# A change to a kernel

A Trainium2 kernel in Tile for eight cores. Each change is traced through the code before it is run; then its result is given, and at the end why.

## The inputs

From the reference program:

~~~python
D_MODEL = 1024
BATCH = 1
SEQ = 1024
DEPTH = 1
N_META = 16
CHUNK = 64
HG_HEADS = 4
HG_DK = 128
HG_DV = 128
GDN_HEADS = 4
GDN_DK = 128
GDN_DV = 128
CONV_W = 4
HG_WIDTH = HG_HEADS * HG_DK
GDN_WIDTH = GDN_HEADS * GDN_DV
D_MIX = HG_WIDTH + GDN_WIDTH
IN_COLS = 4 * HG_WIDTH + 4 * GDN_WIDTH + 2 * GDN_HEADS
EPS = 1e-6
kernel_name = "hymba_hgrn2_gated_deltanet_layer"
_drawn_inputs = setup_float32
def setup_float32(seed: int = 0) -> dict:
    key = jax.random.key(0)
    ks = jax.random.split(key, 14)
    f32 = jnp.float32
    x = jax.random.normal(ks[0], (BATCH, SEQ, D_MODEL), f32)
    meta_tokens = jax.random.normal(ks[1], (N_META, D_MODEL), f32)
    norm_w = 1.0 + 0.02 * jax.random.normal(ks[2], (DEPTH, D_MODEL), f32)
    w_in = jax.random.normal(ks[3], (DEPTH, D_MODEL, IN_COLS), f32) * D_MODEL ** -0.5
    conv_w = jax.random.normal(ks[4], (DEPTH, CONV_W, 3 * GDN_WIDTH), f32) * CONV_W ** -0.5
    hg_lb_logits = 0.5 * jax.random.normal(ks[5], (DEPTH + 1, HG_WIDTH), f32)
    hg_norm_w = 1.0 + 0.02 * jax.random.normal(ks[6], (DEPTH, HG_DV), f32)
    gdn_A_log = jnp.log(jax.random.uniform(ks[7], (DEPTH, GDN_HEADS), f32, 1.0, 16.0))
    dt = jnp.exp(jax.random.uniform(ks[8], (DEPTH, GDN_HEADS), f32, jnp.log(0.001), jnp.log(0.1)))
    gdn_dt_bias = dt + jnp.log(-jnp.expm1(-dt))
    gdn_norm_w = 1.0 + 0.02 * jax.random.normal(ks[9], (DEPTH, GDN_DV), f32)
    w_out = jax.random.normal(ks[10], (DEPTH, D_MIX, D_MODEL), f32) * D_MIX ** -0.5
    final_norm_w = 1.0 + 0.02 * jax.random.normal(ks[11], (D_MODEL,), f32)
    return {"x": x, "meta_tokens": meta_tokens, "norm_w": norm_w, "w_in": w_in, "conv_w": conv_w,
            "hg_lb_logits": hg_lb_logits, "hg_norm_w": hg_norm_w, "gdn_A_log": gdn_A_log,
            "gdn_dt_bias": gdn_dt_bias, "gdn_norm_w": gdn_norm_w, "w_out": w_out,
            "final_norm_w": final_norm_w}
def setup_float32(seed=0):
    import zlib
    import numpy as np
    out = dict(_drawn_inputs(seed))
    spreads = {}
    factors = {'norm_w': 3.43, 'hg_norm_w': 7.387, 'gdn_norm_w': 7.229, 'final_norm_w': 2.829}
    for name, (base, spread) in spreads.items():
        noise = np.random.default_rng([zlib.crc32(name.encode()), seed]).standard_normal(out[name].shape)
        drawn = base * np.exp(spread * noise) if base else spread * noise
        out[name] = __import__('jax').numpy.asarray(drawn.astype(out[name].dtype))
    for name, factor in factors.items():
        out[name] = (out[name] * factor).astype(out[name].dtype)
    return out
def setup_inputs():
    return {k: jnp.asarray(v).astype(jnp.bfloat16) for k, v in setup_float32(0).items()}
~~~

## The kernel

This version passes the check below. Parts that the changes do not touch are left out, as marked.

~~~python
import numpy as np
from concourse import mybir, bass
from concourse.libnrt import PhysicalAddress, get_dma_mask_from_physical, logical_to_physical_core_id
ACT = mybir.ActivationFunctionType
ALU = mybir.AluOpType
BF = mybir.dt.bfloat16
F32 = mybir.dt.float32
U16 = mybir.dt.uint16
NEG = -30000.0
SET_SILU = "silu_and_others"
SET_LNEXP = "natural_log_exp_and_others"
T = 528
NT = 264
EPS = 1e-6
def input_shard_spec():
    return {}
def _rank_target(arm, rank):
    l = arm.logical
    t = logical_to_physical_core_id(l - l % 8 + rank, arm.node_id_4)
    pa = PhysicalAddress.from_phys(t, node_id=arm.node_id_4)
    return pa.pnc, pa.rid, get_dma_mask_from_physical(arm.pa.phys, t)
def _consts():
# ... lines 23 to 54 left out
def kernel(tc, ins, outs):
    with tc.manual_schedule():
        _kernel(tc, ins, outs)
def _kernel(tc, ins, outs):
    nc = tc.nc
    out = outs[0]
    V, S, G, PE, SP = nc.vector, nc.scalar, nc.gpsimd, nc.tensor, nc.sync
# ... lines 62 to 66 left out
    with ExitStack() as es:
# ... lines 68 to 71 left out
        def sb(name, shape, dt=BF):
            return P1.tile(shape, dt, name=name)
        def psbig(name):
            return psP.tile([128, 2, 512], F32, name=name, tag="big")
        def ps(name, shape=(128, 512), dt=F32):
            return psM.tile(list(shape), dt, name=name, tag="m")
        cw = cb_np.shape[1]
        CB = sb("CB", [128, cw])
        CF = sb("CF", [128, 24], F32)
        def C(k):
            o, n = off[k]
            return CB[:, o:o + n]
        ident = C("ident")
# ... lines 85 to 97 left out
        S.dma_start(out=CB[:, 0:n0], in_=cb_d[:, 0:n0])
        S.dma_start(out=xp[16:32, :], in_=x[0, 496:512, :])
# ... lines 100 to 106 left out
        wraw = {}
        def load_w(name, base, t=None):
            if t is None:
                t = sb("w_" + name, [128, 8, 128])
            wraw[name] = t
            SP.dma_start(out=t[:, :, 0:128], in_=w_in[0, :, bass.ds(j128 + base, 128)].rearrange("(k p) c -> p k c", p=128))
        def load_x(i):
            SP.dma_start(out=xt[i][:], in_=x[0, bass.ds(half * 512 + 128 * i, 128), :])
# ... lines 115 to 151 left out
        AT = sb("AT", [128, 4, 128])
        gout = sb("gout", [128, 7, 1024])
        LV = (1, 2, 4, 8, 16, 32, 64)
        Zt = {b: sb("Z%d" % b, [128, 4, 128]) for b in LV}
# ... lines 156 to 162 left out
        def eps_rsqrt(o, ssq, n, parts):
            t = P2.tile([128, 1], F32, name="rs_t", tag="rs_t")
            S.activation(t[0:parts], ssq, ACT.Ln, scale=1.0 / n, bias=epst[0:parts])
            S.activation(o, t[0:parts], ACT.Exp, scale=-0.5)
# ... lines 167 to 170 left out
        def conv_diag(nm, eng):
            g = {"gq": 0, "gk": 1, "gv": 2}[nm]
            for tap in range(4):
                c = 3 * tap + g
                eng.tensor_scalar(dg[nm, tap][:], ident, cvw[:, c:c + 1], 1.0, op0=ALU.mult, op1=ALU.mult)
# ... lines 176 to 181 left out
        RB = sb("RB", [128, T], F32)
# ... lines 183 to 185 left out
        def x_sq(i):
            xx, n = (xp, 32) if i == 0 else (xt[i - 1], 128)
            S.activation(scrA[0:n], xx[:], ACT.Square, accum_out=ssq[0:n, i:i + 1])
        def x_rs(a, b):
            t = P2.tile([128, 5], F32, name="rs_x", tag="rs_x")
            S.activation(t[:, a:b], ssq[:, a:b], ACT.Ln, scale=1.0 / 1024, bias=epst[:])
            S.activation(rs[:, a:b], t[:, a:b], ACT.Exp, scale=-0.5)
        def x_split(a, b):
            V.tensor_copy(rsb[:, 0, a:b], rs[:, a:b])
            V.tensor_tensor(rsb[:, 1, a:b], rs[:, a:b], rsb[:, 0, a:b], op=ALU.subtract)
        def x_rb(h):
            p = rbp[h] = ps("rb%d" % h)
            parts = [(0, 0, 32, selm[:]), (16, 1, 128, ident), (144, 2, 128, ident[:, 0:120])] if h == 0 else \
                [(0, 2, 128, ident[:, 120:128]), (8, 3, 128, ident), (136, 4, 128, ident)]
            for o, c, k, r in parts:
                n = r.shape[-1]
                for i in range(2):
                    PE.matmul(p[:, o:o + n], lhsT=rsb[0:k, i, c:c + 1].to_broadcast([k, 128]), rhs=r, start=(i == 0), stop=(i == 1), skip_group_check=True)
            if h == 0:
                for i in range(2):
                    PE.matmul(p[0:16, 300:301], lhsT=selm[:], rhs=rsb[0:32, i, 0:1], start=(i == 0), stop=(i == 1), skip_group_check=True)
        def x_rbc(h):
            S.copy(RB[:, h * NT:(h + 1) * NT], rbp[h][:, 0:NT])
            if h == 0:
                S.copy(rst[0:16, 4:5], rbp[0][0:16, 300:301])
        def x_tr(i):
            if i < 4:
                pt = ps("pt%d" % i, (128, 8, 128), BF)
                for k in range(8):
                    PE.transpose(pt[:, k, :], xt[i][:, k * 128:(k + 1) * 128], ident)
            else:
                pt = ps("ptp", (128, 8, 16), F32)
                for k in range(8):
                    PE.matmul(pt[:, k, :], lhsT=xp[0:32, k * 128:(k + 1) * 128], rhs=selm[:], start=True, stop=True)
            uts[i] = pt
        def x_ev(i):
            o, n = (16 + 128 * i, 128) if i < 4 else (0, 16)
            V.tensor_tensor(uT[:, :, o:o + n], uts[i][:], nwb[:].unsqueeze(2).to_broadcast([128, 8, n]), op=ALU.mult)
        def proj_half(w, p, h):
            for k in range(8):
                PE.matmul(p, lhsT=w[:, k, 0:128], rhs=uT[:, k, h * NT:(h + 1) * NT], start=(k == 0), stop=(k == 7))
        pjs = {}
        def proj_raw_pe(nm, h):
            pjs[nm, h] = ps("pj_%s%d" % (nm, h), (128, NT))
            proj_half(wraw[nm], pjs[nm, h][:], h)
        def raw_evac(nm, h):
            V.tensor_tensor(raw[nm][:, 3 + h * NT:3 + (h + 1) * NT], pjs[nm, h][:], RB[:, h * NT:(h + 1) * NT], op=ALU.mult)
        def proj_raw(nm, h):
            proj_raw_pe(nm, h)
            raw_evac(nm, h)
        cvT = {nm: sb(nm + "T", [128, T]) for nm in ("gk", "gq", "gv")}
        def conv_half(nm, h):
            pcv = ps("cv_%s%d" % (nm, h), (128, NT))
            for tap in range(4):
                PE.matmul(pcv[:], lhsT=dg[nm, tap][:], rhs=raw[nm][:, h * NT + tap:h * NT + tap + NT], start=(tap == 0), stop=(tap == 3))
            S.activation(cvT[nm][:, h * NT:(h + 1) * NT], pcv[:], ACT.Silu)
        def warm(n):
            pw_ = ps("pwarm")
            for _ in range(n):
                PE.matmul(pw_[:], lhsT=wz[:, 0:128], rhs=wz[:], start=True, stop=True)
# ... lines 246 to 304 left out
        for b in LV:
            G.memset(Zt[b][:], 0.0)
        G.memset(AT[:], 0.0)
        SP.dma_start(out=xr[0:64, :], in_=x[0, bass.ds(pid * 64, 64), :])
        SP.dma_start(out=xr[64:128, :], in_=x[0, bass.ds(pid * 64 + 512, 64), :])
        SP.dma_start(out=fnw[:], in_=ins["final_norm_w"][:].unsqueeze(0).to_broadcast([128, 1024]))
        chunks = [(16 + 128 * c, 128) for c in range(4)] + [(0, 16)]
        kT, qT, vgT = cvT["gk"], cvT["gq"], cvT["gv"]
        sqk = sb("sqk", [128, T])
        sqq = sb("sqq", [128, T])
        V.tensor_tensor(sqk[:], kT[:], kT[:], op=ALU.mult)
        V.tensor_tensor(sqq[:], qT[:], qT[:], op=ALU.mult)
        S.preload_act_table_set(SET_LNEXP)
# ... lines 318 to 322 left out
        for c in (4, 0, 1, 2, 3):
            o, n = chunks[c]
            bnk, col = (c // 2, 130 * (c % 2)) if c < 4 else (0, 260)
            for k in range(8):
                PE.matmul(pv[0:n, bnk, col:col + 130], lhsT=uT[:, k, o:o + n], rhs=wvab[:, k, :], start=(k == 0), stop=(k == 7))
        pst = ps("pst")
        for c, (o, n) in enumerate(chunks):
            PE.matmul(pst[0:n, c:c + 1], lhsT=sqk[:, o:o + n], rhs=C("ones")[:, 0:1], start=True, stop=True)
            PE.matmul(pst[0:n, 5 + c:6 + c], lhsT=sqq[:, o:o + n], rhs=C("ones")[:, 0:1], start=True, stop=True)
        PE.matmul(pst[0:16, 16:32], lhsT=kT[:, 0:16], rhs=kT[:, 0:16], start=True, stop=True)
        aexp = sb("aexp", [128, 4], F32)
        e1 = sb("e1", [128, 2, 5], F32)
        l1 = sb("l1", [128, 2, 5], F32)
        lnr = sb("lnr", [128, 10], F32)
        lf = sb("lf", [128, T], F32)
        S.activation(aexp[:], ald[:, 0, :], ACT.Exp)
        S.activation(lbt[:, 1:2], lbt[:, 0:1], ACT.Exp)
        S.activation(lbt[:, 2:3], lbt[:, 1:2], ACT.Ln, bias=1.0)
        naex = sb("naex", [128, 5], F32)
        V.tensor_scalar(naex[:], aexp[:, bass.ds(jv, 1)].to_broadcast([128, 5]), -1.0, None, op0=ALU.mult)
        V.tensor_scalar(naex[:, 4:5], naex[:, 4:5], m16, None, op0=ALU.mult)
        dtm = sb("dtm", [128, 2, 1], F32)
        V.memset(dtm[:], 0.0)
        V.tensor_copy(dtm[:, 0, :], ald[:, 1, bass.ds(jv, 1)])
        YI = [psbig("Y0"), None]
        vh = sb("vh", [128, 5, 128])
        def act1(o, i, fn, **k3):
            def go():
                S.activation(o, i, fn, **k3)
            return go
        f_e = act1(fE[:], fE[:], ACT.Exp)
        f_l = act1(fE[:], fE[:], ACT.Ln, bias=1.0)
        def conv_gv(h):
            pcv = ps("cv_gv%d" % h, (128, NT))
            for tap in range(4):
                PE.matmul(pcv[:], lhsT=dg["gv", tap][:], rhs=raw["gv"][:, h * NT + tap:h * NT + tap + NT], start=(tap == 0), stop=(tap == 3))
            return [lambda: V.tensor_scalar(gvS[:, h * NT:(h + 1) * NT], pcv[:], -43.0, None, op0=ALU.max)]
        def proj_unit(nm, h):
            p = ps("pj_%s%d" % (nm, h), (128, NT))
            proj_half(wraw[nm], p[:], h)
            return p
        for c in range(2):
            PE.matmul(YI[0][:, c, 0:128], lhsT=kT[:, chunks[c][0]:chunks[c][0] + 128], rhs=kT[:, chunks[c][0]:chunks[c][0] + 128], start=True, stop=True)
        pf0 = proj_unit("f", 0)
        pf1 = proj_unit("f", 1)
        proj_raw_pe("gv", 0)
        pvm = pv[:, :, 0:260].rearrange("p b (c n) -> p b c n", n=130)
        for c in (4, 0, 1, 2, 3):
            if c < 4:
                S.activation(vh[:, c, :], pvm[:, c // 2, c % 2, 0:128], ACT.Copy, scale=rst[:, c:c + 1])
            else:
                S.activation(vh[0:16, 4, :], pv[0:16, 0, 260:388], ACT.Copy, scale=rst[0:16, 4:5])
        for c in range(5):
            n = chunks[c][1]
            src = pvm[:, c // 2, c % 2, 128:130] if c < 4 else pv[0:16, 0, 388:390]
            V.scalar_tensor_tensor(adt[0:n, :, c:c + 1].rearrange("p a c -> p (a c)"), src, rst[0:n, c:c + 1], dtm[0:n, :, 0], op0=ALU.mult, op1=ALU.add)
        nab = sb("nab", [128, 2, 5], F32)
        V.scalar_tensor_tensor(nab[:], adt[:], -1.0, adt[:], op0=ALU.mult, op1=ALU.min)
        S.activation(e1[:], nab[:], ACT.Exp)
        S.activation(l1[:], e1[:], ACT.Ln, bias=1.0)
        V.tensor_scalar(st[:, 0:4], pst[:, 0:4], EPS, None, op0=ALU.add)
        V.tensor_scalar(st[0:16, 4:5], pst[0:16, 4:5], EPS, None, op0=ALU.add)
        V.tensor_scalar(st[:, 5:9], pst[:, 5:9], EPS, 128.0, op0=ALU.add, op1=ALU.mult)
        V.tensor_scalar(st[0:16, 9:10], pst[0:16, 9:10], EPS, 128.0, op0=ALU.add, op1=ALU.mult)
# ... lines 387 to 401 left out
        V.tensor_tensor(fE[:, NT:T], pf1[:], RB[:, NT:T], op=ALU.mult)
        V.tensor_scalar(lbt[:, 3:4], lbt[:, 2:3], -1.0, None, op0=ALU.mult)
        for i in range(2):
            PE.matmul(pst[:, 32:37], lhsT=C("tri"), rhs=gzs[:, i, :], start=(i == 0), stop=(i == 1))
        for i in range(2):
            PE.matmul(pst[:, 37:42], lhsT=C("ones"), rhs=gzs[:, i, :], start=(i == 0), stop=(i == 1))
        proj_raw_pe("gv", 1)
        YI[1] = psbig("Y1")
        for c in range(2, 4):
            PE.matmul(YI[1][:, c - 2, 0:128], lhsT=kT[:, chunks[c][0]:chunks[c][0] + 128], rhs=kT[:, chunks[c][0]:chunks[c][0] + 128], start=True, stop=True)
        gam, gl = pst[:, 32:37], pst[:, 37:42]
        spl = sb("spl", [128, 2, 3, 5])
        V.scalar_tensor_tensor(wsk, lnr[:, 0:5], -0.5, gam, op0=ALU.mult, op1=ALU.subtract)
        V.tensor_tensor(bst, bst, gam, op=ALU.add)
        V.scalar_tensor_tensor(wtq, lnr[:, 5:10], -0.5, gam, op0=ALU.mult, op1=ALU.add)
        V.tensor_copy(spl[:, 0, 0:1, :], exin[:, 1:2, :])
        V.tensor_copy(spl[:, 0, 1:3, :], exin[:, 4:6, :])
        V.tensor_tensor(spl[:, 1, 0:1, :], exin[:, 1:2, :], spl[:, 0, 0:1, :], op=ALU.subtract)
        V.tensor_tensor(spl[:, 1, 1:3, :], exin[:, 4:6, :], spl[:, 0, 1:3, :], op=ALU.subtract)
        raw_evac("gv", 0)
        raw_evac("gv", 1)
        gvS = sb("gvS", [128, T])
        gvE = sb("gvE", [128, T], F32)
        V.tensor_scalar(fE[:], fE[:], 43.0, None, op0=ALU.min)
        f_e()
        f_l()
        V.tensor_tensor(exin[:, 0, :], gl, wsk, op=ALU.add)
        V.tensor_copy(exin[:, 2, :], gl)
        def YW(c, a, b=None):
            return YI[c // 2][:, c % 2, a:(a + 128 if b is None else b)]
        def expo(p, r, q, c, mask, n=128, start=True):
            k2 = dict(skip_group_check=True)
            for i in range(2):
                PE.matmul(p, lhsT=spl[0:n, i, r, c:c + 1].to_broadcast([n, n]), rhs=ident[0:n, 0:n], start=start and i == 0, stop=False, **k2)
            if q is not None:
                expo2(p, q, c, mask, n)
        def expo2(p, q, c, mask, n=128):
            for i in range(2):
                PE.matmul(p, lhsT=ident[0:n, 0:n], rhs=spl[0:n, i, q, c:c + 1].to_broadcast([n, n]), start=False, stop=False, skip_group_check=True)
            PE.matmul(p, lhsT=ident[0:n, 0:n], rhs=C(mask)[0:n, 0:n], start=False, stop=True, skip_group_check=True)
        dec = sb("dec", [128, 5, 128], F32)
        Am = sb("Am", [128, 5, 128])
        for c in range(4):
            expo(YW(c, 384), 1, 0, c, "nstrict", start=False)
            if c % 2 == 1:
                S.activation(dec[:, c - 1:c + 1, :], YI[c // 2][:, :, 384:512], ACT.Exp)
        exo = sb("exo", [128, 4, 5], F32)
        S.activation(exo[:], exin[:, 0:4, :], ACT.Exp)
        ckd, ckb, egl, beta = (exo[:, i, :] for i in range(4))
        kw = dict(start=False, stop=True, skip_group_check=True)
        WT = [P1.tile([128, 2, 128], BF, name="WT%d" % g) for g in range(2)]
        XT = [P1.tile([128, 2, 128], BF, name="XT%d" % g) for g in range(2)]
        def blk(t, b, odd):
            return t.rearrange("p c (m h n) -> p c m h n", h=2, n=b)[:, :, :, odd, :]
        def mkb(b, odd, m=2):
            v = C("inv%d" % b).rearrange("p (m h n) -> p m h n", h=2, n=b)[:, :, odd, :]
            return v.unsqueeze(1).to_broadcast([128, m, 64 // b, b])
        for g in range(2):
            a = 2 * g
            V.tensor_tensor(Am[:, a:a + 2, :], YI[g][:, :, 0:128], dec[:, a:a + 2, :], op=ALU.mult)
            V.tensor_tensor(blk(Zt[1][:, a:a + 2, :], 1, 0), blk(Am[:, a:a + 2, :], 1, 0), mkb(1, 0), op=ALU.mult)
            for i in range(2):
                c = a + i
                PE.matmul(YW(c, 128), lhsT=Am[:, c, :], rhs=ident, start=True, stop=True, skip_group_check=True)
            for i in range(2):
                c = a + i
                PE.matmul(YW(c, 0), lhsT=ident, rhs=Am[:, c, :], **kw)
                PE.matmul(YW(c, 256), lhsT=ident, rhs=ident, **kw)
            S.copy(WT[g][:], YI[g][:, :, 128:256])
            G.tensor_copy(XT[g][:], ident.unsqueeze(1).to_broadcast([128, 2, 128]))
        V.tensor_scalar(exo[:, 1::2, 4:5], exo[:, 1::2, 4:5], m16, None, op0=ALU.mult)
        def inv_evac(g, b):
            a = 2 * g
            if b > 1:
                V.tensor_tensor(blk(Zt[b][:, a:a + 2, :], b, 0), blk(YI[g][:, :, 0:128], b, 0), mkb(b, 0), op=ALU.mult)
                if b < 64:
                    S.copy(WT[g][:], YI[g][:, :, 128:256])
                (S.copy if g == 0 else V.tensor_copy)(blk(XT[g][:], b // 2, 1), blk(YI[g][:, :, 256:384], b // 2, 1))
        def inv_mm(g, b):
            for i in range(2):
                c = 2 * g + i
                Z = Zt[b][:, c, :]
                if b < 64:
                    ze = Z.rearrange("p (m h n) -> p m h n", h=2, n=b)[:, :, 0, :]
                    oe = YW(c, 0).rearrange("p (m h n) -> p m h n", h=2, n=b)[:, :, 0, :]
                    PE.matmul(oe, lhsT=WT[g][:, i, :], rhs=ze, **kw)
            for i in range(2):
                c = 2 * g + i
                Z = Zt[b][:, c, :]
                if b < 32:
                    PE.matmul(YW(c, 128), lhsT=Z, rhs=WT[g][:, i, :], **kw)
                xo = XT[g][:, i, :].rearrange("p (m h n) -> p m h n", h=2, n=b)[:, :, 1, :]
                oo = YW(c, 256).rearrange("p (m h n) -> p m h n", h=2, n=b)[:, :, 1, :]
                PE.matmul(oo, lhsT=Z, rhs=xo, **kw)
        qg = sb("qg", [128, 4, 128])
        qkd = sb("qkd", [128, 4, 128])
# ... lines 498 to 500 left out
        def bc(col, n, a, b):
            return col[0:n, a:b].unsqueeze(2).to_broadcast([n, b - a, 128])
# ... lines 503 to 505 left out
        def f_pqk():
            hold["pqk"] = ps("pqk", (128, 4, 128))
            for c in range(4):
                o = chunks[c][0]
                PE.matmul(hold["pqk"][:, c, :], lhsT=kT[:, o:o + 128], rhs=qT[:, o:o + 128], start=True, stop=True)
        def f_pd2():
            p = hold["pd2"] = ps("pd2", (128, 4, 128))
            for c in range(4):
                expo(p[:, c, :], 2, None, c, None, start=(c == 0))
            return [lambda: S.activation(eq[:], p[:], ACT.Exp)]
        def f_pd2m():
            p = hold["pd2"]
            for c in range(4):
                expo2(p[:, c, :], 1, c, "nincl")
            def post():
                S.activation(dec2[:], p[:], ACT.Exp)
                G.tensor_tensor(qg[:], eq[:], qT[:, 16:T].rearrange("p (c n) -> p c n", n=128), op=ALU.mult)
            def post2():
                V.tensor_tensor(qkd[:], hold["pqk"][:], dec2[:], op=ALU.mult)
            return [post, post2]
        def f_pk():
            p = hold["pk"] = ps("pk", (128, 4, 2, 128), BF)
            for c in range(4):
                o = chunks[c][0]
                PE.transpose(p[:, c, 0, :], kT[:, o:o + 128], ident)
                PE.transpose(p[:, c, 1, :], vgT[:, o:o + 128], ident)
            return [lambda: V.tensor_tensor(ukv[:, 0:4, 0:128], p[:, :, 1, :], bc(beta, 128, 0, 4), op=ALU.mult),
                    lambda: V.tensor_tensor(ukv[:, 0:4, 128:256], p[:, :, 0, :], bc(ckb, 128, 0, 4), op=ALU.mult),
                    lambda: V.tensor_tensor(kdB[:, 0:4, :], p[:, :, 0, :], bc(ckd, 128, 0, 4), op=ALU.mult)]
        uw = sb("uw", [128, 5, 256])
        i16 = ident[0:16, 0:16]
        ZX = {b: sb("ZX%d" % b, [16, 16]) for b in (1, 2, 4, 8)}
        WXs = sb("WXs", [16, 32])
        def px_a():
            p = hold["px"] = pst[0:16, 128:512]
            expo(p[:, 48:64], 1, 0, 4, "nstrict", 16)
            def post():
                S.activation(dec[0:16, 4, 0:16], p[:, 48:64], ACT.Exp)
            def post2():
                V.tensor_tensor(Am[0:16, 4, 0:16], pst[0:16, 16:32], dec[0:16, 4, 0:16], op=ALU.mult)
                V.tensor_tensor(ZX[1][:], Am[0:16, 4, 0:16], C("inv1")[0:16, 0:16], op=ALU.mult)
            return [post, post2]
        def px_b():
            p = hold["px"]
            a = Am[0:16, 4, 0:16]
            PE.matmul(p[:, 16:32], lhsT=a, rhs=i16, start=True, stop=True, skip_group_check=True)
            PE.matmul(p[:, 0:16], lhsT=i16, rhs=a, **kw)
            PE.matmul(p[:, 32:48], lhsT=i16, rhs=i16, **kw)
            return [lambda: V.tensor_copy(WXs[:], p[:, 16:48])]
        def px_level(b):
            def go():
                p = hold["px"]
                if b < 8:
                    PE.matmul(p[:, 0:16], lhsT=WXs[:, 0:16], rhs=ZX[b][:], **kw)
                PE.matmul(p[:, 16:48], lhsT=ZX[b][:], rhs=WXs[:], **kw)
                def post():
                    if b < 8:
                        V.tensor_tensor(ZX[2 * b][:], p[:, 0:16], C("inv%d" % (2 * b))[0:16, 0:16], op=ALU.mult)
                    V.tensor_copy(WXs[:], p[:, 16:48])
                return [post]
            return go
        def px_t():
            pxt = hold["pxt"] = ps("pxt", (16, 2, 128), BF)
            PE.transpose(pxt[:, 0, :], kT[:, 0:16], ident)
            PE.transpose(pxt[:, 1, :], vgT[:, 0:16], ident)
            def post():
                V.tensor_tensor(kdB[0:16, 4:5, :], pxt[:, 0:1, :], bc(ckd, 16, 4, 5), op=ALU.mult)
                V.tensor_tensor(ukv[0:16, 4:5, 0:128], pxt[:, 1:2, :], bc(beta, 16, 4, 5), op=ALU.mult)
            return [post]
        def px_u():
            p = hold["px"]
            PE.matmul(p[:, 128:256], lhsT=WXs[:, 16:32], rhs=ukv[0:16, 4, 0:128], start=True, stop=True)
            return [lambda: V.tensor_copy(uw[0:16, 4, 0:128], p[:, 128:256])]
        Gc = sb("Gc", [128, T], F32)
        Gm = Gc[:, 16:T]
        Eiq = sb("Eiq", [128, 512])
        Qin = sb("Qin", [128, 512])
        Dk = sb("Dk", [128, T], F32)
        Eik = sb("Eik", [128, T])
# ... lines 585 to 588 left out
        X = {b: sb("X%d" % b, [128, 512]) for b in (64, 32, 16)}
# ... lines 590 to 593 left out
        Kd = sb("Kd", [128, 512])
        cdec = sb("cdec", [128, 4], F32)
        def vw(t, b):
            return t.rearrange("p (c n) -> p c n", n=b)
        def hb(t, b):
            return t.rearrange("p (c h n) -> p c h n", h=2, n=b)
        def hg_scan():
            V.tensor_tensor_scan(Gc[:, 0:272], smask[:, 0:272], lf[:, 0:272], 0.0, op0=ALU.mult, op1=ALU.add)
        def hg_scan2():
            V.tensor_tensor_scan(Gc[:, 272:T], smask[:, 272:T], lf[:, 272:T], 0.0, op0=ALU.mult, op1=ALU.add)
            G.tensor_tensor(vw(Dk[:, 16:T], 128), vw(Gm, 128)[:, :, 127:128].to_broadcast([128, 4, 128]), vw(Gm, 128), op=ALU.subtract)
            G.tensor_tensor(Dk[:, 0:16], Gc[:, 15:16].to_broadcast([128, 16]), Gc[:, 0:16], op=ALU.subtract)
        def hg_d():
            for b in (64, 32, 16):
                g4, d4 = hb(Gm, b), hb(Dl[b][:], b)
                ref = g4[:, :, 0, b - 1:b].to_broadcast([128, 512 // (2 * b), b])
                G.tensor_tensor(d4[:, :, 0, :], ref, g4[:, :, 0, :], op=ALU.subtract)
                G.tensor_tensor(d4[:, :, 1, :], g4[:, :, 1, :], ref, op=ALU.subtract)
            G.tensor_tensor(vw(Dd[:], 16), vw(Gm, 16), vw(Gm, 16)[:, :, 7:8].to_broadcast([128, 32, 16]), op=ALU.subtract)
        def hg_dd():
            V.tensor_scalar(Dd[:], Dd[:], 60.0, -60.0, op0=ALU.min, op1=ALU.max)
        def hg_eiq():
            S.activation(cdec[:], vw(Gm, 128)[:, :, 127:128].rearrange("p c n -> p (c n)"), ACT.Exp)
            S.activation(Eiq[:], Gm, ACT.Exp)
            return [lambda: G.tensor_tensor(Qin[:], Eiq[:], qh[:, 16:T], op=ALU.mult)]
        def hg_eik():
            S.activation(Eik[:], Dk[:], ACT.Exp)
            return [lambda: G.tensor_tensor(Kin[:], Eik[:], kh[:], op=ALU.mult)]
        def hg_dq():
            S.activation(Edq[:], Dd[:], ACT.Exp)
            return [lambda: V.tensor_tensor(Qd[:], Edq[:], qh[:, 16:T], op=ALU.mult)]
        def hg_dk():
            S.activation(Edk[:], Dd[:], ACT.Exp, scale=-1.0)
            return [lambda: V.tensor_tensor(Kd[:], Edk[:], kh[:, 16:T], op=ALU.mult)]
        def hg_x(b):
            def go():
                S.activation(El[b][:], Dl[b][:], ACT.Exp)
                def post():
                    x4, e4 = hb(X[b][:], b), hb(El[b][:], b)
                    V.tensor_tensor(x4[:, :, 0, :], e4[:, :, 0, :], hb(kh[:, 16:T], b)[:, :, 0, :], op=ALU.mult)
                    V.tensor_tensor(x4[:, :, 1, :], e4[:, :, 1, :], hb(qh[:, 16:T], b)[:, :, 1, :], op=ALU.mult)
                return [post]
            return go
        def hg_kt():
            pkt = ps("pkt", (128, 5, 128), BF)
            for c, (o, n) in enumerate(chunks):
                PE.transpose(pkt[0:n, c, :], Kin[:, o:o + n], ident)
            def post():
                S.copy(KinT[:, 0:4, :], pkt[:, 0:4, :])
                S.copy(KinT[0:16, 4, :], pkt[0:16, 4, :])
            return [post]
        def idg_go():
            for c in range(4):
                G.tensor_scalar(idg[:, c, :], ident, egl[:, c:c + 1], 1.0, op0=ALU.mult, op1=ALU.mult)
        zs = {nm: sb(nm + "_s", [128, T]) for nm in ("zg", "zh", "q")}
        def half_unit(nm, h, part, eng):
            def go():
                if part == 0:
                    hold[nm, h] = ps("pj_%s%d" % (nm, h), (128, NT))
                p, w = hold[nm, h], wraw[nm]
                for k in range(4 * part, 4 * part + 4):
                    PE.matmul(p[:], lhsT=w[:, k, 0:128], rhs=uT[:, k, h * NT:(h + 1) * NT], start=(k == 0), stop=(k == 7))
                if part == 1:
                    dst = zs[nm][:, h * NT:(h + 1) * NT]
                    def post():
                        V.tensor_tensor(dst, p[:], RB[:, h * NT:(h + 1) * NT], op=ALU.mult)
                        if h == 1:
                            V.tensor_scalar(zs[nm][:], zs[nm][:], -43.0, None, op0=ALU.max)
                    return [post]
            return go
        def f_k():
            S.activation(kf[:], fE[:], ACT.Exp, scale=-1.0, bias=lbt[:, 3:4])
            def post():
                V.tensor_scalar(kf[:, 0:16], kf[:, 0:16], m128, None, op0=ALU.mult)
                G.tensor_copy(kh[:], kf[:])
                S.activation(lf[:], kf[:], ACT.Ln, scale=-(1.0 - 1e-7), bias=1.0)
            return [post]
        zE = {"q": fE, "zg": sb("zgE", [128, T], F32), "zh": sb("zhE", [128, T], F32)}
        zsg = {nm: sb(nm + "S", [128, 512]) for nm in ("zg", "zh")}
        def z_e(nm):
            return act1(zE[nm][:], zs[nm][:], ACT.Exp, scale=-1.0)
        def z_l(nm):
            return act1(zE[nm][:], zE[nm][:], ACT.Ln, bias=1.0)
        def z_s(nm):
            def go():
                if nm == "q":
                    S.activation(qh[:], zE[nm][:], ACT.Exp, scale=-1.0)
                    return [lambda: V.tensor_tensor(qh[:], zs[nm][:], qh[:], op=ALU.mult)]
                S.activation(zsg[nm][:], zE[nm][:, 16:T], ACT.Exp, scale=-1.0)
                return [lambda: V.tensor_tensor(zsg[nm][:], zs[nm][:, 16:T], zsg[nm][:], op=ALU.mult)]
            return go
        pend = []
        def slot(fs):
            nxt = []
            for f in fs:
                r = f()
                if r:
                    nxt.append(r)
            return nxt
        def run_pend():
            cur = pend[:]
            pend.clear()
            for r in cur:
                r[0]()
                if len(r) > 1:
                    pend.append(r[1:])
        gv_e = act1(gvE[:], gvS[:], ACT.Exp, scale=-1.0)
        gv_l = act1(gvE[:], gvE[:], ACT.Ln, bias=1.0)
        def gv_s():
            S.activation(vgT[:], gvE[:], ACT.Exp, scale=-1.0)
            return [lambda: V.tensor_tensor(vgT[:], vgT[:], gvS[:], op=ALU.mult)]
        def hu(nm, h, part):
            return half_unit(nm, h, part, V)
        Q = [
            [lambda: conv_gv(0), f_k], [lambda: conv_gv(1)],
            [hu("q", 0, 0), px_a, gv_e], [hu("q", 0, 1), hg_scan],
            [hu("q", 1, 0), px_b, gv_l], [hu("q", 1, 1), hg_scan2, px_level(1)],
            [f_pqk, px_level(2), gv_s], [f_pd2, px_level(4), hg_eik],
            [f_pd2m, px_level(8)], [f_pk, idg_go],
            [hu("zg", 0, 0), hg_kt, z_e("q")], [hu("zg", 0, 1), z_l("q")],
            [hu("zg", 1, 0), px_t], [hu("zg", 1, 1), hg_d, z_s("q")],
        ]
        k_ = 0
        for b in LV:
            for g in range(2):
                inv_evac(g, b)
                inv_mm(g, b)
                run_pend()
                pend.extend(slot(Q[k_]))
                k_ += 1
        for g in range(2):
            (S.copy if g == 0 else V.tensor_copy)(blk(XT[g][:], 64, 1), blk(YI[g][:, :, 256:384], 64, 1))
        PT = sb("PT", [128, 4, 128])
        Qe = sb("Qe", [128, 4, 128])
        PP1 = sb("PP1", [128, 128])
        SG = sb("SG", [128, 4, 128])
        stsend = sb("stsend", [128, 2, 128])
        SHf = sb("SHf", [128, 4, 128], F32)
        SHb = sb("SHb", [128, 4, 128])
        puws = []
        for g in range(2):
            puw = ps("puw%d" % g, (128, 2, 256))
            puws.append(puw)
            for i in range(2):
                PE.matmul(puw[:, i, :], lhsT=XT[g][:, i, :], rhs=ukv[:, 2 * g + i, :], start=True, stop=True)
        px_u_post = px_u()
        pend.append(hg_eiq())
        V.tensor_copy(uw[:, 0:2, 128:256], puws[0][:, :, 128:256])
        S.copy(uw[:, 0:2, 0:128], puws[0][:, :, 0:128])
        px_u_post[0]()
        V.tensor_copy(uw[:, 2:4, 128:256], puws[1][:, :, 128:256])
        S.copy(uw[:, 2:4, 0:128], puws[1][:, :, 0:128])
        while pend:
            run_pend()
        z_e("zg")()
        z_l("zg")()
        zg_post = z_s("zg")()
        pws = {}
        pcs = ps("pcs", (128, 4, 128))
        pws[0] = psbig("pw0")
        pws[2] = psbig("pw2")
        for a in (0, 2):
            for i in range(2):
                PE.matmul(pws[a][:, 0, 128 * i:128 * i + 128], lhsT=uw[:, a + i, 128:256], rhs=kdB[:, a + i, :], start=True, stop=True)
            if a == 0:
                PE.matmul(pcs[:, 0, :], lhsT=kdB[0:16, 4, :], rhs=uw[0:16, 4, 0:128], start=True, stop=True)
                V.tensor_copy(SG[:, 0, :], pcs[:, 0, :])
            V.tensor_tensor(PT[:, a:a + 2, :], idg[:, a:a + 2, :], pws[a][:, 0, 0:256].rearrange("p (i n) -> p i n", n=128), op=ALU.subtract)
        PPs = {1: PP1}
        pR = ps("pR", (128, 4, 128))
        def hg_r():
            PE.matmul(pcs[:, 1, :], lhsT=KinT[0:16, 4, :], rhs=vh[0:16, 4, :], start=True, stop=True)
            for c in range(4):
                PE.matmul(pR[:, c, :], lhsT=KinT[:, c, :], rhs=vh[:, c, :], start=True, stop=True)
            V.tensor_copy(SHf[:, 0, :], pcs[:, 1, :])
            S.copy(SHb[:, 0, :], pcs[:, 1, :])
        def hg_s(c):
            dst = SHf[:, c + 1, :] if c < 3 else stsend[:, 0, :]
            V.scalar_tensor_tensor(dst, SHf[:, c, :], cdec[:, c:c + 1], pR[:, c, :], op0=ALU.mult, op1=ALU.add)
            if c < 3:
                G.tensor_copy(SHb[:, c + 1, :], SHf[:, c + 1, :])
        def qe(a):
            V.tensor_tensor(Qe[:, a:a + 2, :], qg[:, a:a + 2, :], pws[a][:, 1, 0:256].rearrange("p (i n) -> p i n", n=128), op=ALU.subtract)
        def qe_pe(a):
            for i in range(2):
                PE.matmul(pws[a][:, 1, 128 * i:128 * i + 128], lhsT=uw[:, a + i, 128:256], rhs=qkd[:, a + i, :], start=True, stop=True)
        for c in range(4):
            pcc = ps("pcc%d" % c, (128, 2, 128))
            PE.matmul(pcc[:, 0, :], lhsT=kdB[:, c, :], rhs=uw[:, c, 0:128], start=True, stop=False)
            PE.matmul(pcc[:, 0, :], lhsT=PT[:, c, :], rhs=SG[:, c, :], start=False, stop=True)
            if c == 0:
                PE.matmul(pcc[:, 1, :], lhsT=kdB[:, 0, :], rhs=uw[:, 0, 128:256], start=True, stop=True)
            if c in (1, 2):
                PE.matmul(pcc[:, 1, :], lhsT=PT[:, c, :], rhs=PPs[c][:], start=True, stop=True)
            V.tensor_copy(SG[:, c + 1, :] if c < 3 else stsend[:, 1, :], pcc[:, 0, :])
            if c == 0:
                V.tensor_tensor(PP1[:], idg[:, 0, :], pcc[:, 1, :], op=ALU.subtract)
                hg_r()
            if c in (1, 2):
                PPs[c + 1] = sb("PP%d" % (c + 1), [128, 128])
                S.copy(PPs[c + 1][:], pcc[:, 1, :])
            hg_s(c)
            if c == 0:
                hg_dd()
                pend.append(hg_dq())
                qe_pe(0)
            if c == 1:
                pend.append(hg_dk())
                qe_pe(2)
        for h in range(2):
            hu("zh", h, 0)()
            hu("zh", h, 1)()[0]()
        stall = sb("stall", [128, 8, 256])
        with tc.collective(replica_groups=group8, shared_outs=[stall[:]], sems=1) as col:
            (recv,) = col.sems
            inc = col.remote_dma_broadcast_einops(stall[:], stsend[:].rearrange("p a b -> p (a b)"), remote_sem=recv, repeat="R p f -> S p R f")
            col.wait_inc(recv, inc, acquire=[stall[:]])
        for f in (hg_x(16), hg_x(32), hg_x(64)):
            pend.append(f())
        run_pend()
        for f in (z_e, z_l):
            f("zh")()
        pend.append(z_s("zh")())
        pend.append(zg_post)
        qe(0)
        qe(2)
        QQ = sb("QQ", [128, 4, 128])
        G.tensor_copy(QQ[:, 0, :], Qe[:, 0, :])
        pA = ps("pA", (128, 4, 128))
        for c in range(4):
            o = 128 * c
            PE.matmul(pA[:, c, :], lhsT=Kd[:, o:o + 128], rhs=Qd[:, o:o + 128], start=True, stop=True)
        for c in range(4):
            o = 128 * c
            for b in (16, 32, 64):
                for s0 in range(0, 128, 2 * b):
                    PE.matmul(pA[s0:s0 + b, c, s0 + b:s0 + 2 * b], lhsT=X[b][:, o + s0:o + s0 + b], rhs=X[b][:, o + s0 + b:o + s0 + 2 * b], start=True, stop=True)
        um = C("upper").bitcast(U16).unsqueeze(1).to_broadcast([128, 4, 128])
        V.copy_predicated(AT[:], um, pA[:])
        while pend:
            run_pend()
        pqq = ps("pqq", (128, 3, 128))
        for c in (1, 2, 3):
            PE.matmul(pqq[:, c - 1, :], lhsT=PPs[c][:], rhs=Qe[:, c, :], start=True, stop=True)
        V.tensor_copy(QQ[:, 1:4, :], pqq[:])
        cc = sb("cc", [128, 4], F32)
        V.tensor_copy(cc[:, 1:2], cdec[:, 0:1])
        V.tensor_tensor(cc[:, 2:3], cc[:, 1:2], cdec[:, 1:2], op=ALU.mult)
        V.tensor_tensor(cc[:, 3:4], cc[:, 2:3], cdec[:, 2:3], op=ALU.mult)
        QH = sb("QH", [128, 512])
        V.tensor_copy(QH[:, 0:128], Qin[:, 0:128])
        for c in (1, 2, 3):
            V.tensor_scalar(QH[:, 128 * c:128 * c + 128], Qin[:, 128 * c:128 * c + 128], cc[:, c:c + 1], None, op0=ALU.mult)
        zh, zg = zsg["zh"], zsg["zg"]
        im1 = sb("im1", [128, 1], F32)
        V.tensor_scalar(im1[:], m128, -1.0, 1.0, op0=ALU.mult, op1=ALU.add)
        pog = ps("pog")
        poh = ps("poh")
        for c in range(4):
            sl = slice(128 * c, 128 * c + 128)
            PE.matmul(pog[:, sl], lhsT=uw[:, c, 0:128], rhs=qkd[:, c, :], start=(c == 0), stop=False, skip_group_check=True)
            PE.matmul(pog[:, sl], lhsT=SG[:, c, :], rhs=Qe[:, c, :], **kw)
        for c in range(4):
            sl = slice(128 * c, 128 * c + 128)
            PE.matmul(poh[:, sl], lhsT=SHb[:, c, :], rhs=Qin[:, sl], start=(c == 0), stop=False, skip_group_check=True)
            PE.matmul(poh[:, sl], lhsT=vh[:, c, :], rhs=AT[:, c, :], **kw)
        Sin = sb("Sin", [128, 256])
        V.tensor_scalar(Sin[:], stall[:, bass.ds(jv * 2, 1), :].rearrange("p o f -> p (o f)"), im1[:], None, op0=ALU.mult)
        for c in range(4):
            sl = slice(128 * c, 128 * c + 128)
            PE.matmul(poh[:, sl], lhsT=Sin[:, 0:128], rhs=QH[:, sl], **kw)
        for c in range(4):
            sl = slice(128 * c, 128 * c + 128)
            PE.matmul(pog[:, sl], lhsT=Sin[:, 128:256], rhs=QQ[:, c, :], **kw)
        ysend = xt[3][:].rearrange("p (h n) -> p h n", h=2)
        yall = sb("yall", [128, 2, 8, 64])
        gt = []
        for hh, po, z in ((0, poh, zh), (1, pog, zg)):
            sq = sb("sq%d" % hh, [128, 512])
            S.activation(sq[:], po[:], ACT.Square)
# ... lines 874 to 876 left out
            V.scalar_tensor_tensor(t1[:], po[:], pc[:, 56 + hh:57 + hh], z[:], op0=ALU.mult, op1=ALU.mult)
            gt.append((pm, t1))
        for hh in range(2):
            pm, t1 = gt[hh]
            lm = Dl[(64, 32)[hh]]
            S.activation(lm[:], pm[:], ACT.Ln, scale=1.0 / 128, bias=epst[:])
            rr = sb("rr%d" % hh, [128, 512])
            S.activation(rr[:], lm[:], ACT.Exp, scale=-0.5)
            V.tensor_tensor(ysend[:, hh, :], t1[:], rr[:], op=ALU.mult)
            with tc.collective(replica_groups=group8, shared_outs=[yall[:, hh]], sems=1) as col:
# ... lines 887 to 909 left out
        NP = 4
        W = 1024 // NP
# ... lines 912 to 928 left out
        for n in range(NP):
            sl = slice(W * n, W * n + W)
            for h in range(2):
                (SP if h == 0 else S).dma_start(out=out[0, 512 * h + 64:512 * h + 512, sl].rearrange("(r i) d -> i r d", i=64), in_=gout[64 * h:64 * h + 64, :, sl])
~~~

## The check

Each version is built for the chip and then run in the instruction-level simulator with its race detector on. The run must end, and the outputs must be finite and agree with the reference within bounds. A version can fail by a data race, a semaphore race, a deadlock, NaN or inf, wrong values, a read of memory that it has not written, or a refusal by the build. The simulator fills memory that was never written with NaN and refuses most reads of bytes that still belong to an earlier tile. Tile gives a tile its slot at its first write; tiles of one tag take their slots in the order in which the code first writes them, while other ready work may be reordered; a deadlock over slots is found when the kernel is built.

## Change 1, to the kernel above

~~~diff
--- before.py
+++ after.py
@@ -362,7 +362,7 @@
             proj_half(wraw[nm], p[:], h)
             return p
         for c in range(2):
-            PE.matmul(YI[0][:, c, 0:128], lhsT=kT[:, chunks[c][0]:chunks[c][0] + 128], rhs=kT[:, chunks[c][0]:chunks[c][0] + 128], start=True, stop=True)
+            PE.matmul(YI[0][:, 0, 128 * c:128 * c + 128], lhsT=kT[:, chunks[c][0]:chunks[c][0] + 128], rhs=kT[:, chunks[c][0]:chunks[c][0] + 128], start=True, stop=True)
         pf0 = proj_unit("f", 0)
         pf1 = proj_unit("f", 1)
         proj_raw_pe("gv", 0)
@@ -408,7 +408,7 @@
         proj_raw_pe("gv", 1)
         YI[1] = psbig("Y1")
         for c in range(2, 4):
-            PE.matmul(YI[1][:, c - 2, 0:128], lhsT=kT[:, chunks[c][0]:chunks[c][0] + 128], rhs=kT[:, chunks[c][0]:chunks[c][0] + 128], start=True, stop=True)
+            PE.matmul(YI[1][:, 0, 128 * (c - 2):128 * (c - 2) + 128], lhsT=kT[:, chunks[c][0]:chunks[c][0] + 128], rhs=kT[:, chunks[c][0]:chunks[c][0] + 128], start=True, stop=True)
         gam, gl = pst[:, 32:37], pst[:, 37:42]
         spl = sb("spl", [128, 2, 3, 5])
         V.scalar_tensor_tensor(wsk, lnr[:, 0:5], -0.5, gam, op0=ALU.mult, op1=ALU.subtract)
@@ -428,7 +428,11 @@
         V.tensor_tensor(exin[:, 0, :], gl, wsk, op=ALU.add)
         V.tensor_copy(exin[:, 2, :], gl)
         def YW(c, a, b=None):
-            return YI[c // 2][:, c % 2, a:(a + 128 if b is None else b)]
+            o = 128 * (c % 2) + (256 if a >= 256 else 0)
+            return YI[c // 2][:, 1 if a in (128, 256) else 0, o:o + 128]
+        def YG(g, a):
+            o = 256 if a >= 256 else 0
+            return YI[g][:, 1 if a in (128, 256) else 0, o:o + 256].rearrange("p (c n) -> p c n", n=128)
         def expo(p, r, q, c, mask, n=128, start=True):
             k2 = dict(skip_group_check=True)
             for i in range(2):
@@ -444,7 +448,7 @@
         for c in range(4):
             expo(YW(c, 384), 1, 0, c, "nstrict", start=False)
             if c % 2 == 1:
-                S.activation(dec[:, c - 1:c + 1, :], YI[c // 2][:, :, 384:512], ACT.Exp)
+                S.activation(dec[:, c - 1:c + 1, :], YG(c // 2, 384), ACT.Exp)
         exo = sb("exo", [128, 4, 5], F32)
         S.activation(exo[:], exin[:, 0:4, :], ACT.Exp)
         ckd, ckb, egl, beta = (exo[:, i, :] for i in range(4))
@@ -458,25 +462,25 @@
             return v.unsqueeze(1).to_broadcast([128, m, 64 // b, b])
         for g in range(2):
             a = 2 * g
-            V.tensor_tensor(Am[:, a:a + 2, :], YI[g][:, :, 0:128], dec[:, a:a + 2, :], op=ALU.mult)
+            V.tensor_tensor(Am[:, a:a + 2, :], YG(g, 0), dec[:, a:a + 2, :], op=ALU.mult)
             V.tensor_tensor(blk(Zt[1][:, a:a + 2, :], 1, 0), blk(Am[:, a:a + 2, :], 1, 0), mkb(1, 0), op=ALU.mult)
             for i in range(2):
                 c = a + i
-                PE.matmul(YW(c, 128), lhsT=Am[:, c, :], rhs=ident, start=True, stop=True, skip_group_check=True)
+                PE.matmul(YW(c, 128), lhsT=Am[:, c, :], rhs=ident, start=(i == 0), stop=True, skip_group_check=True)
             for i in range(2):
                 c = a + i
-                PE.matmul(YW(c, 0), lhsT=ident, rhs=Am[:, c, :], **kw)
+                PE.matmul(YW(c, 0), lhsT=ident, rhs=Am[:, c, :], start=(i == 0), stop=True, skip_group_check=True)
                 PE.matmul(YW(c, 256), lhsT=ident, rhs=ident, **kw)
-            S.copy(WT[g][:], YI[g][:, :, 128:256])
+            S.copy(WT[g][:], YG(g, 128))
             G.tensor_copy(XT[g][:], ident.unsqueeze(1).to_broadcast([128, 2, 128]))
         V.tensor_scalar(exo[:, 1::2, 4:5], exo[:, 1::2, 4:5], m16, None, op0=ALU.mult)
         def inv_evac(g, b):
             a = 2 * g
             if b > 1:
-                V.tensor_tensor(blk(Zt[b][:, a:a + 2, :], b, 0), blk(YI[g][:, :, 0:128], b, 0), mkb(b, 0), op=ALU.mult)
+                V.tensor_tensor(blk(Zt[b][:, a:a + 2, :], b, 0), blk(YG(g, 0), b, 0), mkb(b, 0), op=ALU.mult)
                 if b < 64:
-                    S.copy(WT[g][:], YI[g][:, :, 128:256])
-                (S.copy if g == 0 else V.tensor_copy)(blk(XT[g][:], b // 2, 1), blk(YI[g][:, :, 256:384], b // 2, 1))
+                    S.copy(WT[g][:], YG(g, 128))
+                S.copy(blk(XT[g][:], b // 2, 1), blk(YG(g, 256), b // 2, 1))
         def inv_mm(g, b):
             for i in range(2):
                 c = 2 * g + i
@@ -722,7 +726,7 @@
                 pend.extend(slot(Q[k_]))
                 k_ += 1
         for g in range(2):
-            (S.copy if g == 0 else V.tensor_copy)(blk(XT[g][:], 64, 1), blk(YI[g][:, :, 256:384], 64, 1))
+            S.copy(blk(XT[g][:], 64, 1), blk(YG(g, 256), 64, 1))
         PT = sb("PT", [128, 4, 128])
         Qe = sb("Qe", [128, 4, 128])
         PP1 = sb("PP1", [128, 128])
@@ -737,17 +741,11 @@
             for i in range(2):
                 PE.matmul(puw[:, i, :], lhsT=XT[g][:, i, :], rhs=ukv[:, 2 * g + i, :], start=True, stop=True)
         px_u_post = px_u()
-        pend.append(hg_eiq())
         V.tensor_copy(uw[:, 0:2, 128:256], puws[0][:, :, 128:256])
-        S.copy(uw[:, 0:2, 0:128], puws[0][:, :, 0:128])
+        S.copy(uw[:, 2:4, 128:256], puws[1][:, :, 128:256])
+        V.tensor_copy(uw[:, 0:2, 0:128], puws[0][:, :, 0:128])
+        S.copy(uw[:, 2:4, 0:128], puws[1][:, :, 0:128])
         px_u_post[0]()
-        V.tensor_copy(uw[:, 2:4, 128:256], puws[1][:, :, 128:256])
-        S.copy(uw[:, 2:4, 0:128], puws[1][:, :, 0:128])
-        while pend:
-            run_pend()
-        z_e("zg")()
-        z_l("zg")()
-        zg_post = z_s("zg")()
         pws = {}
         pcs = ps("pcs", (128, 4, 128))
         pws[0] = psbig("pw0")
@@ -792,29 +790,38 @@
             if c in (1, 2):
                 PPs[c + 1] = sb("PP%d" % (c + 1), [128, 128])
                 S.copy(PPs[c + 1][:], pcc[:, 1, :])
-            hg_s(c)
             if c == 0:
+                hg_s(0)
+                run_pend()
                 hg_dd()
-                pend.append(hg_dq())
+                dq = hg_dq()
                 qe_pe(0)
             if c == 1:
-                pend.append(hg_dk())
+                hg_s(1)
+                dk = hg_dk()
                 qe_pe(2)
-        for h in range(2):
-            hu("zh", h, 0)()
-            hu("zh", h, 1)()[0]()
+                run_pend()
+            if c == 2:
+                hg_s(2)
+                hg_s(3)
+                dx = [hg_x(b)() for b in (16, 32, 64)]
+        while pend:
+            run_pend()
         stall = sb("stall", [128, 8, 256])
         with tc.collective(replica_groups=group8, shared_outs=[stall[:]], sems=1) as col:
             (recv,) = col.sems
             inc = col.remote_dma_broadcast_einops(stall[:], stsend[:].rearrange("p a b -> p (a b)"), remote_sem=recv, repeat="R p f -> S p R f")
             col.wait_inc(recv, inc, acquire=[stall[:]])
-        for f in (hg_x(16), hg_x(32), hg_x(64)):
-            pend.append(f())
-        run_pend()
-        for f in (z_e, z_l):
-            f("zh")()
-        pend.append(z_s("zh")())
-        pend.append(zg_post)
+        for r in (dq, dk, *dx):
+            r[0]()
+        hg_eiq()[0]()
+        hu("zh", 0, 0)()
+        zh0_post = hu("zh", 0, 1)()
+        hu("zh", 1, 0)()
+        zh1_post = hu("zh", 1, 1)()
+        z_e("zg")()
+        z_l("zg")()
+        zg_post = z_s("zg")()
         qe(0)
         qe(2)
         QQ = sb("QQ", [128, 4, 128])
@@ -830,20 +837,24 @@
                     PE.matmul(pA[s0:s0 + b, c, s0 + b:s0 + 2 * b], lhsT=X[b][:, o + s0:o + s0 + b], rhs=X[b][:, o + s0 + b:o + s0 + 2 * b], start=True, stop=True)
         um = C("upper").bitcast(U16).unsqueeze(1).to_broadcast([128, 4, 128])
         V.copy_predicated(AT[:], um, pA[:])
-        while pend:
-            run_pend()
         pqq = ps("pqq", (128, 3, 128))
         for c in (1, 2, 3):
             PE.matmul(pqq[:, c - 1, :], lhsT=PPs[c][:], rhs=Qe[:, c, :], start=True, stop=True)
-        V.tensor_copy(QQ[:, 1:4, :], pqq[:])
+        S.copy(QQ[:, 1:4, :], pqq[:])
         cc = sb("cc", [128, 4], F32)
         V.tensor_copy(cc[:, 1:2], cdec[:, 0:1])
         V.tensor_tensor(cc[:, 2:3], cc[:, 1:2], cdec[:, 1:2], op=ALU.mult)
         V.tensor_tensor(cc[:, 3:4], cc[:, 2:3], cdec[:, 2:3], op=ALU.mult)
         QH = sb("QH", [128, 512])
-        V.tensor_copy(QH[:, 0:128], Qin[:, 0:128])
+        G.tensor_copy(QH[:, 0:128], Qin[:, 0:128])
         for c in (1, 2, 3):
-            V.tensor_scalar(QH[:, 128 * c:128 * c + 128], Qin[:, 128 * c:128 * c + 128], cc[:, c:c + 1], None, op0=ALU.mult)
+            G.tensor_scalar(QH[:, 128 * c:128 * c + 128], Qin[:, 128 * c:128 * c + 128], cc[:, c:c + 1], 1.0, op0=ALU.mult, op1=ALU.mult)
+        zh0_post[0]()
+        zh1_post[0]()
+        z_e("zh")()
+        z_l("zh")()
+        zh_post = z_s("zh")()
+        zg_post[0]()
         zh, zg = zsg["zh"], zsg["zg"]
         im1 = sb("im1", [128, 1], F32)
         V.tensor_scalar(im1[:], m128, -1.0, 1.0, op0=ALU.mult, op1=ALU.add)
@@ -859,6 +870,7 @@
             PE.matmul(poh[:, sl], lhsT=vh[:, c, :], rhs=AT[:, c, :], **kw)
         Sin = sb("Sin", [128, 256])
         V.tensor_scalar(Sin[:], stall[:, bass.ds(jv * 2, 1), :].rearrange("p o f -> p (o f)"), im1[:], None, op0=ALU.mult)
+        zh_post[0]()
         for c in range(4):
             sl = slice(128 * c, 128 * c + 128)
             PE.matmul(poh[:, sl], lhsT=Sin[:, 0:128], rhs=QH[:, sl], **kw)
~~~

### Trace

1. The hunks, in order.
 - Y0 products: chunk c goes from bank c of `YI[0]` to bank 0, columns 128c.
 - Y1 products: the same for chunks 2 and 3.
 - `YW` is remapped and `YG` is new: offsets 0 and 384 go to bank 0, 128 and 256 to bank 1, two chunks side by side.
 - The `dec` exponential reads `YG(c // 2, 384)`.
 - Inversion setup: `start` flags change, evacuations use `YG`, and the XT copy always runs on `S`.
 - The final XT copy does the same.
 - After `px_u`: the `uw` copies are dealt out anew; `pend.append(hg_eiq())`, the drain of `pend` and the zg gate are removed.
 - Chunk loop: `hg_s` moves under conditions, `run_pend` is called inside, and `hg_dq`, `hg_dk`, `hg_x` activations are issued here.
 - After the collective: posts, `hg_eiq()[0]()`, zh projections, zg gate.
 - The `pqq` copy goes to `S`, `QH` to `G`; the zh gate and both gate posts move.
 - `zh_post[0]()` follows `Sin`.

2. Bank 0 of `YI[0]`, products. c=0 writes columns 0:128 with start=True; c=1 writes 128:256 with start=True. Does the second start destroy the first product? The Trainium skill's PSUM page says a start clears the has_written bits over the bank, not the data. Nothing accumulates onto the raw product, and `V` reads it once for `Am`. The data stays.

3. Exponents. `expo(YW(c, 384), ..., start=False)` gives o = 128·(c%2)+256: c=0 takes 256:384, c=1 takes 384:512 of bank 0. The c=1 product's start left those bits clear, so the first matmul of each overwrites and the four after it add. c=2 and 3 repeat this in `YI[1]`. `YG(0, 384)` covers 256:512, split into two chunks of 128, which matches `dec[:, 0:2, :]`.

4. Setup for g=0. `YW(0,128)` is bank 1, 0:128, start=True, clearing bank 1; `YW(1,128)` is 128:256 with start=False on clear bits, so it overwrites. Then `YW(0,0)` starts bank 0 afresh, with the raw products already consumed, since its rhs `Am` depends on them and on `dec`. `YW(1,0)` has start=False on clear bits and overwrites. `YW(c,256)` lands at 256:512 of bank 1, whose bits the W start cleared. All later `**kw` matmuls into `YI[0]` meet set bits and add. g=1 is the same in `YI[1]`.

5. Views in the levels. At b=2, `blk(YG(g, 0), 2, 0)` has dims [128, 2, 32, 2], the shape of `blk(Zt[2][:, a:a + 2, :], 2, 0)`. At b=64, `blk(YG(g, 256), 32, 1)` matches `blk(XT[g][:], 32, 1)`. The last copy uses block 64. Shapes agree at first, middle and last trips.

6. What is in `pend` when the drain is removed? Slot 9 leaves three `f_pk` posts, which run at k_=10, 11 and 12. The `px_t` post runs at k_=13. Slot 13 then leaves two: the `zg` half 1 evacuation and the `z_s("q")` multiply into `qh`. Both now wait until `run_pend()` in the c==0 trip.

7. Does the held `pj_zg1` starve tag "m"? The pool's size is in left-out lines, but pst, pf0, pf1 and the gv half overlap in program order earlier, so at least four slots likely exist. At the `puw` writes the live set is pst, pj_zg1, puw0, puw1: four. Before `pcs` is written, `px_u_post[0]()` and the `uw` copies free three. At c=0 the set is pj_zg1, pcs, pcc0, pR: four again, each new one preceded in program order by the frees it needs. Then `run_pend()` frees pj_zg1. After the collective: pj_zh0, pj_zh1, pA, pqq, four; the zh posts come before `pog`. No cycle shows.

8. Reads of `qh` after its multiply moved: the `hg_dq`, `hg_x` and `hg_eiq` posts all come after the collective, later than c==0. That order holds.

9. What went away with `pend.append(hg_eiq())`? Its body is
 `S.activation(cdec[:], vw(Gm, 128)[:, :, 127:128]..., ACT.Exp)` and
 `S.activation(Eiq[:], Gm, ACT.Exp)`,
 with the Qin multiply as its post. In the earlier code it ran before the chunk loop. Now the only call is `hg_eiq()[0]()`, after the collective block. Is either of `cdec` or `Eiq` read earlier?

10. `Eiq` and `Qin`: first reads are the post itself, `QH`, and the `poh` matmuls, all later. Those close.

11. `cdec`: trip c=0 now calls `hg_s(0)` directly after `hg_r()`. Its line is
 `V.scalar_tensor_tensor(dst, SHf[:, c, :], cdec[:, c:c + 1], pR[:, c, :], op0=ALU.mult, op1=ALU.add)`.
 With c=0 it reads `cdec[:, 0:1]`. `cdec = sb("cdec", [128, 4], F32)` is a fresh tile, and no other printed line writes it; the diff adds no second writer. The left-out lines after its creation (874 to 876, 887 to 909) lie beyond the loop. The read therefore stands in program order ahead of the only write.

12. Could the scheduler place the write first? A dependency from writer to reader is traced from program order, so a later write is ordered after an earlier read, not before it. `manual_schedule` gives no ground for a swap either. Trips c=1 and c=2 read columns 1, 2 and 3 (through `hg_s(1)`, `hg_s(2)`, `hg_s(3)`), also before the write. At that time the tile has had no first write and hence no data; if bytes are read at all they are NaN in the simulator, flowing into `SHf`, `SHb` and `stsend[:, 0, :]`.

13. Remaining places, briefly. `hg_s(2)` and `hg_s(3)` at c==2 find `SHf` filled by the previous trips and `stsend` complete before the send. `hg_dd()` precedes both `hg_dq()` and `hg_dk()`. `G.tensor_scalar` on `QH` has SBUF operands only, including `cc`, written by `V` above it, so GpSimd touches no PSUM. The `cc` reads of `cdec` come after `hg_eiq`. `zs["zh"]` is written by both zh posts before `z_e("zh")`. `zg_post` and `zh_post` precede the `t1` products. `xt` and the collectives are untouched.

14. Weighing. The relayout of `YI`, the bits and the slots hold up. The deciding fault is `cdec`: `hg_s(0)` reads a tile whose only writer, `hg_eiq`, was moved past the whole chunk loop. It is met on every schedule and is certain. NaN in the state would be its consequence, but the unwritten read itself comes first, whether caught at the build's tracing or in the run. The forecast is a failure by a read of memory never written.

Verdict before the run: it reads memory that it has not written, or goes out of bounds (chance of passing: 3 in 100).

### Result

The version read memory that it had not written, or went out of bounds.

~~~text
concourse.bass_interp.WorkerFailure: Worker process crashed during simulation: 1 (exit code 1), 2 (exit code 1), 3 (exit code 1), 4 (exit code 1), 5 (exit code 1), 6 (exit code 1), 7 (exit code 1), 8 (exit code 1)
Worker 1 raised RuntimeError: Attempt to read data for sbuf tensor cdec_674 (id: 137) accessed memory that's uninitialized
(The other workers' errors are in this exception's `raised`, and on stderr.)
~~~

## Trying a fix

Step 11 found this fault: the message's `cdec_674` is the tile that `hg_s(0)` reads through `cdec[:, 0:1]` before its only writer, `hg_eiq`, runs. The repair must write `cdec` before the chunk loop; `Eiq` and `Qin` can keep their later place.

~~~diff
--- before.py
+++ after.py
@@ -618,5 +618,4 @@
             V.tensor_scalar(Dd[:], Dd[:], 60.0, -60.0, op0=ALU.min, op1=ALU.max)
         def hg_eiq():
-            S.activation(cdec[:], vw(Gm, 128)[:, :, 127:128].rearrange("p c n -> p (c n)"), ACT.Exp)
             S.activation(Eiq[:], Gm, ACT.Exp)
             return [lambda: G.tensor_tensor(Qin[:], Eiq[:], qh[:, 16:T], op=ALU.mult)]
@@ -742,4 +741,5 @@
                 PE.matmul(puw[:, i, :], lhsT=XT[g][:, i, :], rhs=ukv[:, 2 * g + i, :], start=True, stop=True)
         px_u_post = px_u()
+        S.activation(cdec[:], vw(Gm, 128)[:, :, 127:128].rearrange("p c n -> p (c n)"), ACT.Exp)
         V.tensor_copy(uw[:, 0:2, 128:256], puws[0][:, :, 128:256])
         S.copy(uw[:, 2:4, 128:256], puws[1][:, :, 128:256])
~~~

`hg_scan2` has filled `Gc` in slot 5, so the moved exponential has its source, and all four columns of `cdec` stand before `hg_s(0)`. It takes no new tile and no PSUM slot. The risk left is a second fault that the crash hid: the bank layout of `YI`, or an alias in a left-out line. The printed orders hold, so a pass is likely. Chance of passing: 85 in 100.

The patched version passed the check.

The pass confirms that `cdec` is now written before the four `hg_s` calls, and the check found no second fault behind the crash; the patched version was not run on a chip. The two hunks cure the fault and were tested only together. Nothing that the change set out to do is undone: the `Eiq` exponential and the `Qin` multiply stay after the collective. Directly before the chunk loop the line would also precede every reader.

## Why change 1 failed

A tile must be written before it is read, by the check's statement. Before the change, `pend.append(hg_eiq())` ran the function's body ahead of the chunk loop, and that protected the `hg_s` calls.

A chip would be harmed too. By the code, the chunk states `SHf[:, 1:4, :]` and `stsend[:, 0, :]` would be computed with whatever bytes lay in `cdec` (not run).

The trace in hindsight. The forecast was right. Steps 9 and 11 decided it.

Step 11 is false in "The left-out lines after its creation (874 to 876, 887 to 909)": 912 to 928 are left out as well, and they too lie beyond the loop.

Step 13 is false in "`hg_s(2)` and `hg_s(3)` at c==2 find `SHf` filled by the previous trips": `hg_s(3)` reads `SHf[:, 3, :]`, which `hg_s(2)` writes in the same trip.

Step 14 left open "whether caught at the build's tracing or in the run"; the message says during simulation. Step 7 inferred the size of tag "m" from live tiles, since the pool's line is left out. The patched version's pass supports its finding of no cycle.

To carry over. When a call is moved later in order to defer one of its results, list every tile that the function writes. Here `hg_eiq` wrote both `Eiq` and `cdec`. Every reader of `Eiq` came after the new place, but of the readers of `cdec` only the `cc` lines did, and the four `hg_s` calls came before it.
